# How TensorE matmuls and transposes are handed to the Tile scheduler in a two-layer hybrid-attention step

A Trainium2 kernel in Tile, reviewed for correctness before it was run.

## The reference

~~~python
import jax, jax.numpy as jnp
from jax import lax
import numpy as np
D_MODEL = 1024
BATCH = 1
SEQ = 512
DEPTH = 2
DEC_BATCH = 8
DEC_SEQ = 16
PAST_LEN = 512
CHUNK = 64
Q_BLOCK = 128
EPS = 1e-6
A_CHUNK = 128
A_GROUPS = 4
A_GROUP_DIM = 128
A_HALF = A_GROUPS * A_GROUP_DIM
B_HEADS = 8
B_KV_HEADS = 2
B_HEAD_DIM = 64
B_TOPK_MAX = 256
IDX_HEADS = 8
IDX_DIM = 32
C_HEADS = 8
C_HEAD_DIM = 64
N_BRANCH = 3
D_FF = ((8 * D_MODEL // 3 + 255) // 256) * 256
PLE_DIM = 256
IN_COLS = (2 * A_HALF + (B_HEADS + 2 * B_KV_HEADS) * B_HEAD_DIM + IDX_HEADS * IDX_DIM + IDX_DIM
           + IDX_HEADS + 3 * C_HEADS * C_HEAD_DIM + N_BRANCH * D_MODEL)
kernel_name = 'hybrid_gmlp_dsa_stickbreak_stream_step'
def rms_norm(x, g):
    xf = x.astype(jnp.float32)
    y = xf * lax.rsqrt(jnp.mean(xf * xf, axis=-1, keepdims=True) + EPS)
    return (y * g.astype(jnp.float32)).astype(x.dtype)
def split_columns(z):
    sizes = (A_HALF, A_HALF, B_HEADS * B_HEAD_DIM, B_KV_HEADS * B_HEAD_DIM, B_KV_HEADS * B_HEAD_DIM,
             IDX_HEADS * IDX_DIM, IDX_DIM, IDX_HEADS, C_HEADS * C_HEAD_DIM, C_HEADS * C_HEAD_DIM,
             C_HEADS * C_HEAD_DIM, N_BRANCH * D_MODEL)
    offs, acc = [], 0
    for s in sizes[:-1]:
        acc += s
        offs.append(acc)
    return jnp.split(z, offs, axis=-1)
def to_blocks(a):
    b, s = a.shape[:2]
    return a.reshape(b, s // Q_BLOCK, Q_BLOCK, *a.shape[2:]).swapaxes(0, 1)
def from_blocks(o):
    nb, b, qb = o.shape[:3]
    return o.swapaxes(0, 1).reshape(b, nb * qb, *o.shape[3:])
def gmlp_spatial(u, v, ws, bias):
    b, t, _ = v.shape
    nc = -(-t // A_CHUNK)
    vp = jnp.pad(v, ((0, 0), (0, nc * A_CHUNK - t), (0, 0)))
    vp = vp.reshape(b, nc, A_CHUNK, A_GROUPS, A_GROUP_DIM)
    i = jnp.arange(A_CHUNK)
    mask = (i[None, :] // CHUNK) <= (i[:, None] // CHUNK)
    wm = jnp.where(mask[None], ws, 0)
    mixed = jnp.einsum('gij,bcjgd->bcigd', wm, vp) + bias.T[None, None, :, :, None]
    mixed = mixed.reshape(b, nc * A_CHUNK, A_HALF)[:, :t]
    return u * mixed
def dsa_attend(q, qi, wi, q_pos, k, v, ki, k_pos, topk):
    f32 = jnp.float32
    b, nq = q.shape[:2]
    dots = jnp.einsum('bqhe,ble->bqhl', qi.astype(f32), ki.astype(f32)) * (IDX_DIM ** -0.5)
    score = jnp.einsum('bqhl,bqh->bql', jax.nn.relu(dots), wi.astype(f32))
    admissible = (k_pos[None, :] // CHUNK) <= (q_pos[:, None] // CHUNK)
    score = jnp.where(admissible[None], score, -jnp.inf)
    _, idx = lax.top_k(score, topk)
    valid = (k_pos[idx] // CHUNK) <= (q_pos // CHUNK)[None, :, None]
    gather = jax.vmap(lambda a, ix: a[ix])
    k_sel = gather(k, idx).astype(f32)
    v_sel = gather(v, idx).astype(f32)
    qg = q.reshape(b, nq, B_KV_HEADS, B_HEADS // B_KV_HEADS, B_HEAD_DIM).astype(f32)
    logits = jnp.einsum('bqhgd,bqnhd->bqhgn', qg, k_sel) * (B_HEAD_DIM ** -0.5)
    logits = jnp.where(valid[:, :, None, None, :], logits, -jnp.inf)
    probs = jax.nn.softmax(logits, axis=-1)
    o = jnp.einsum('bqhgn,bqnhd->bqhgd', probs, v_sel)
    return o.reshape(b, nq, B_HEADS * B_HEAD_DIM).astype(q.dtype)
def dsa_prompt(q, qi, wi, k, v, ki):
    s = q.shape[1]
    topk = min(B_TOPK_MAX, s // 4)
    pos = jnp.arange(s)
    def blk(args):
        qb, qib, wib, pb = args
        return dsa_attend(qb, qib, wib, pb, k, v, ki, pos, topk)
    out = lax.map(blk, (to_blocks(q), to_blocks(qi), to_blocks(wi), pos.reshape(s // Q_BLOCK, Q_BLOCK)))
    return from_blocks(out)
def stick_breaking(q, q_pos, k, v, k_pos):
    f32 = jnp.float32
    b, nq = q.shape[:2]
    z = jnp.einsum('bqhd,blhd->bhql', q.astype(f32), k.astype(f32)) * (C_HEAD_DIM ** -0.5)
    mask = k_pos[None, :] < q_pos[:, None]
    log_stay = jnp.where(mask, jax.nn.log_sigmoid(-z), 0.0)
    after = lax.cumsum(log_stay, axis=3, reverse=True) - log_stay
    w = jnp.where(mask, jnp.exp(jax.nn.log_sigmoid(z) + after), 0.0)
    o = jnp.einsum('bhql,blhd->bqhd', w, v.astype(f32))
    return o.reshape(b, nq, C_HEADS * C_HEAD_DIM).astype(q.dtype)
def stick_prompt(q, k, v):
    s = q.shape[1]
    pos = jnp.arange(s)
    def blk(args):
        qb, pb = args
        return stick_breaking(qb, pb, k, v, pos)
    out = lax.map(blk, (to_blocks(q), pos.reshape(s // Q_BLOCK, Q_BLOCK)))
    return from_blocks(out)
def mix_projections(x, prm):
    bsz, t, _ = x.shape
    h = rms_norm(x, prm['norm_mix'])
    au, av, bq, bk, bv, iq, ik, iw, cq, ck, cv, gl = split_columns(h @ prm['w_in'])
    au = jax.nn.gelu(au)
    av = rms_norm(jax.nn.gelu(av), prm['a_vnorm'])
    bq = rms_norm(bq.reshape(bsz, t, B_HEADS, B_HEAD_DIM), prm['b_qnorm'])
    bk = rms_norm(bk.reshape(bsz, t, B_KV_HEADS, B_HEAD_DIM), prm['b_knorm'])
    bv = bv.reshape(bsz, t, B_KV_HEADS, B_HEAD_DIM)
    iq = iq.reshape(bsz, t, IDX_HEADS, IDX_DIM)
    iw = iw * (IDX_HEADS ** -0.5)
    cq = cq.reshape(bsz, t, C_HEADS, C_HEAD_DIM)
    ck = ck.reshape(bsz, t, C_HEADS, C_HEAD_DIM)
    cv = cv.reshape(bsz, t, C_HEADS, C_HEAD_DIM)
    gates = jax.nn.sigmoid(gl + prm['gate_bias']).reshape(bsz, t, N_BRANCH, D_MODEL)
    return au, av, bq, bk, bv, iq, ik, iw, cq, ck, cv, gates
def run_layer(x, p, prm, past):
    au, av, bq, bk, bv, iq, ik, iw, cq, ck, cv, gates = mix_projections(x, prm)
    oa = gmlp_spatial(au, av, prm['a_ws'], prm['a_bias'])
    if past is None:
        ob = dsa_prompt(bq, iq, iw, bk, bv, ik)
        oc = stick_prompt(cq, ck, cv)
    else:
        pbk, pbv, pik, pck, pcv = past
        t = x.shape[1]
        n_past = pbk.shape[1]
        n_keys = n_past + t
        k_pos = jnp.arange(n_keys)
        q_pos = n_past + jnp.arange(t)
        ob = dsa_attend(bq, iq, iw, q_pos,
                        jnp.concatenate([pbk, bk], axis=1), jnp.concatenate([pbv, bv], axis=1),
                        jnp.concatenate([pik, ik], axis=1), k_pos, min(B_TOPK_MAX, n_keys // 4))
        oc = stick_breaking(cq, q_pos, jnp.concatenate([pck, ck], axis=1),
                            jnp.concatenate([pcv, cv], axis=1), k_pos)
    merged = (gates[:, :, 0] * (oa @ prm['w_br_a']) + gates[:, :, 1] * (ob @ prm['w_br_b'])
              + gates[:, :, 2] * (oc @ prm['w_br_c']))
    x = x + merged @ prm['w_out']
    hf = rms_norm(x, prm['norm_ffn'])
    g, up = jnp.split(hf @ prm['w_ffn_in'], 2, axis=-1)
    x = x + (jax.nn.silu(g) * up) @ prm['w_ffn_out']
    ple_gate = jax.nn.sigmoid(rms_norm(x, prm['norm_ple']) @ prm['w_ple_gate'])
    x = x + ple_gate * (p @ prm['w_ple_proj'])
    return x, (bk, bv, ik, ck, cv, av)
def stack_layers(states, i):
    return jnp.stack([s[i] for s in states])
def setup_inputs(seed: int = 0) -> dict:
    key = jax.random.key(seed)
    ks = jax.random.split(key, 32)
    def nrm(k, shape, scale=1.0):
        return jax.random.normal(k, shape, jnp.float32) * scale
    def gain(k, shape):
        return 1.0 + nrm(k, shape, 0.01)
    return {
        'x_prompt': nrm(ks[0], (BATCH, SEQ, D_MODEL)),
        'x_sample': nrm(ks[1], (DEC_BATCH, DEC_SEQ, D_MODEL)),
        'cache_b_k': nrm(ks[2], (DEPTH, DEC_BATCH, PAST_LEN, B_KV_HEADS, B_HEAD_DIM)),
        'cache_b_v': nrm(ks[3], (DEPTH, DEC_BATCH, PAST_LEN, B_KV_HEADS, B_HEAD_DIM)),
        'cache_b_kidx': nrm(ks[4], (DEPTH, DEC_BATCH, PAST_LEN, IDX_DIM)),
        'cache_c_k': nrm(ks[5], (DEPTH, DEC_BATCH, PAST_LEN, C_HEADS, C_HEAD_DIM)),
        'cache_c_v': nrm(ks[6], (DEPTH, DEC_BATCH, PAST_LEN, C_HEADS, C_HEAD_DIM)),
        'p_prompt': nrm(ks[7], (DEPTH, BATCH, SEQ, PLE_DIM)),
        'p_sample': nrm(ks[8], (DEPTH, DEC_BATCH, DEC_SEQ, PLE_DIM)),
        'norm_mix': gain(ks[9], (DEPTH, D_MODEL)),
        'w_in': nrm(ks[10], (DEPTH, D_MODEL, IN_COLS), D_MODEL ** -0.5),
        'gate_bias': nrm(ks[11], (DEPTH, N_BRANCH * D_MODEL), 0.01),
        'a_vnorm': gain(ks[12], (DEPTH, A_HALF)),
        'a_ws': nrm(ks[13], (DEPTH, A_GROUPS, A_CHUNK, A_CHUNK), A_CHUNK ** -0.5),
        'a_bias': 1.0 + nrm(ks[14], (DEPTH, A_GROUPS, A_CHUNK), 0.1),
        'b_qnorm': gain(ks[15], (DEPTH, B_HEAD_DIM)),
        'b_knorm': gain(ks[16], (DEPTH, B_HEAD_DIM)),
        'w_br_a': nrm(ks[17], (DEPTH, A_HALF, D_MODEL), A_HALF ** -0.5),
        'w_br_b': nrm(ks[18], (DEPTH, B_HEADS * B_HEAD_DIM, D_MODEL), (B_HEADS * B_HEAD_DIM) ** -0.5),
        'w_br_c': nrm(ks[19], (DEPTH, C_HEADS * C_HEAD_DIM, D_MODEL), (C_HEADS * C_HEAD_DIM) ** -0.5),
        'w_out': nrm(ks[20], (DEPTH, D_MODEL, D_MODEL), D_MODEL ** -0.5),
        'norm_ffn': gain(ks[21], (DEPTH, D_MODEL)),
        'w_ffn_in': nrm(ks[22], (DEPTH, D_MODEL, 2 * D_FF), D_MODEL ** -0.5),
        'w_ffn_out': nrm(ks[23], (DEPTH, D_FF, D_MODEL), D_FF ** -0.5),
        'norm_ple': gain(ks[24], (DEPTH, D_MODEL)),
        'w_ple_gate': nrm(ks[25], (DEPTH, D_MODEL, D_MODEL), D_MODEL ** -0.5),
        'w_ple_proj': nrm(ks[26], (DEPTH, PLE_DIM, D_MODEL), PLE_DIM ** -0.5),
    }
def reference(x_prompt, x_sample, cache_b_k, cache_b_v, cache_b_kidx, cache_c_k, cache_c_v,
              p_prompt, p_sample, norm_mix, w_in, gate_bias, a_vnorm, a_ws, a_bias, b_qnorm, b_knorm,
              w_br_a, w_br_b, w_br_c, w_out, norm_ffn, w_ffn_in, w_ffn_out, norm_ple, w_ple_gate,
              w_ple_proj):
    yp, ys = x_prompt, x_sample
    new_p, new_s = [], []
    for l in range(DEPTH):
        prm = {
            'norm_mix': norm_mix[l], 'w_in': w_in[l], 'gate_bias': gate_bias[l],
            'a_vnorm': a_vnorm[l], 'a_ws': a_ws[l], 'a_bias': a_bias[l],
            'b_qnorm': b_qnorm[l], 'b_knorm': b_knorm[l],
            'w_br_a': w_br_a[l], 'w_br_b': w_br_b[l], 'w_br_c': w_br_c[l], 'w_out': w_out[l],
            'norm_ffn': norm_ffn[l], 'w_ffn_in': w_ffn_in[l], 'w_ffn_out': w_ffn_out[l],
            'norm_ple': norm_ple[l], 'w_ple_gate': w_ple_gate[l], 'w_ple_proj': w_ple_proj[l],
        }
        yp, st_p = run_layer(yp, p_prompt[l], prm, None)
        ys, st_s = run_layer(ys, p_sample[l], prm,
                             (cache_b_k[l], cache_b_v[l], cache_b_kidx[l], cache_c_k[l], cache_c_v[l]))
        new_p.append(st_p)
        new_s.append(st_s)
    return (yp, ys,
            stack_layers(new_p, 0), stack_layers(new_p, 1), stack_layers(new_p, 2),
            stack_layers(new_p, 3), stack_layers(new_p, 4),
            stack_layers(new_s, 0), stack_layers(new_s, 1), stack_layers(new_s, 2),
            stack_layers(new_s, 3), stack_layers(new_s, 4), stack_layers(new_s, 5))
_drawn_inputs = setup_inputs
def setup_inputs(seed=0):
    import zlib
    import numpy as np
    out = dict(_drawn_inputs(seed))
    spreads = {}
    factors = {'norm_mix': 4.291,
     'gate_bias': 8.0,
     'a_vnorm': 5.789,
     'b_qnorm': 8.0,
     'b_knorm': 5.454,
     'norm_ffn': 5.736,
     'norm_ple': 8.0}
    for name, (base, spread) in spreads.items():
        noise = np.random.default_rng([zlib.crc32(name.encode()), seed]).standard_normal(out[name].shape)
        drawn = base * np.exp(spread * noise) if base else spread * noise
        out[name] = __import__('jax').numpy.asarray(drawn.astype(out[name].dtype))
    for name, factor in factors.items():
        out[name] = (out[name] * factor).astype(out[name].dtype)
    return out
~~~

## The kernel before

This version passed the check below.

Parts that the change does not touch are left out, as marked.

~~~python
from contextlib import ExitStack
import numpy as np
import concourse.bass as bass
import concourse.bacc as bacc
import concourse.tile as tile
from concourse import mybir
F32 = mybir.dt.float32
F32R = mybir.dt.float32r
BF = mybir.dt.bfloat16
U32 = mybir.dt.uint32
AF = mybir.ActivationFunctionType
OP = mybir.AluOpType
AX = mybir.AxisListType
PSUM = bass.MemoryType.PSUM
L = 2
D = 1024
NP, NS = 512, 128
NT = NP + NS
HN = NT // 2
KD = D // 128
EPS = 1e-6
DFF = 2816
FGROUPS = (8, 8, 6)
PAST = 512
NW = 312
N_IQ, N_IK, N_IW, N_CV, N_BV, N_ALL = 0, 256, 288, 296, 808, 936
NK = PAST + 16
NB = 8
TOPK_P, TOPK_S = 128, 132
NEG = -1e30
INADM = -2e38
TAKEN = -3e38
SIGN = 0x80000000
COL = {}
_o = 0
for _n, _w in (("au", 512), ("av", 512), ("bq", 512), ("bk", 128), ("bv", 128), ("iq", 256), ("ik", 32), ("iw", 8),
               ("cq", 512), ("ck", 512), ("cv", 512), ("ga", 1024), ("gb", 1024), ("gc", 1024)):
    COL[_n] = _o
    _o += _w
def _cols(name, first, n):
    return np.arange(COL[name] + first, COL[name] + first + n)
def _bq_cols(j):
    return np.concatenate([_cols("bq", 64 * j, 64), _cols("bq", 64 * (j + 4), 64)])
def _br_b_rows():
    return np.concatenate([np.r_[64 * j:64 * j + 64, 64 * (j + 4):64 * (j + 4) + 64] for j in range(4)])
def _chunk(w, ks, cols):
    return [(w, k, cols) for k in ks]
ORDER = ("cq0 ck0 av0 cq1 av1 ck1 cq2 au0 au1 ck2 cq3 au2 ck3 au3 "
         "bk0 bq0 ga0 ga1 bq1 ga2 bq2 ga3 ga4 bq3 ga5 ga6 ga7")
def layer_units():
    units = []
    def full(name, arg, w, cols):
        units.append((name, arg, [_chunk(w, range(KD), cols)]))
    def av(j):
        c = _cols("av", 256 * j, 256)
        units.append(("av", j, [_chunk("w_in", range(0, 4), c), _chunk("w_in", range(4, 8), c)]))
    def branch(b, c):
        ch = [_chunk("w_in", range(KD), _cols("g" + b, 128 * c, 128))]
        if c % 2 == 0:
            ch.append([("w_br_" + b, k, np.arange(128 * e, 128 * e + 128)) for e in (c, c + 1) for k in range(4)])
        units.append(("merge_" + b, c, ch))
    nb = np.concatenate([_cols("iq", 0, 256), _cols("ik", 0, 32), _cols("iw", 0, 8), _cols("cv", 0, 512), _cols("bv", 0, 128)])
    for j in range(3):
        c = nb[NW * j:NW * j + NW]
        units.append(("nb", j, [_chunk("w_in", r, c) for r in (range(0, 3), range(3, 6), range(6, 8))]))
    for u in ORDER.split():
        name, j = u[:2], int(u[2])
        if name == "av":
            av(j)
        elif name == "ga":
            branch("a", j)
        elif name == "bq":
            full("bq", j, "w_in", _bq_cols(j))
        else:
            full(name, j, "w_in", _cols(name, 128 * j, 128))
    for b in "cb":
        for c in range(KD):
            branch(b, c)
    for c in range(KD):
        full("out", c, "w_out", np.arange(128 * c, 128 * c + 128))
    m0 = 0
    for gi, n in enumerate(FGROUPS):
        for m in range(n):
            lo = 128 * (m0 + m)
            units.append(("ffn", (gi, m), [_chunk("w_ffn_in", range(KD), np.arange(lo, lo + 128)),
                                          _chunk("w_ffn_in", range(KD), np.arange(DFF + lo, DFF + lo + 128))]))
        for c in range(KD):
            units.append(("ffo", (gi, c), [_chunk("w_ffn_out", range(m0, m0 + n), np.arange(128 * c, 128 * c + 128))]))
        m0 += n
    for c in range(KD):
        ch = [_chunk("w_ple_gate", range(KD), np.arange(128 * c, 128 * c + 128))]
        if c % 4 == 0:
            ch.append([("w_ple_proj", k, np.arange(128 * e, 128 * e + 128)) for e in range(c, c + 4) for k in range(2)])
        units.append(("ple", c, ch))
    return units
UNITS = layer_units()
CHUNKS = [ch for u in UNITS for ch in u[2]]
NCH = len(CHUNKS)
CHW = [sum(len(c) for _, _, c in ch) for ch in CHUNKS]
C_ID, C_CM, C_ADM, C_CMS, C_T, C_BO, C_IND, C_PAR, C_N = 0, 128, 256, 384, 400, 416, 418, 426, 442
G_MIX, G_FFN, G_PLE, G_BIAS, G_Q, G_K, G_N = 0, 8, 16, 24, 48, 49, 50
def constants():
    p = np.arange(128)
    c = np.zeros((128, C_N), np.float32)
    c[:, C_ID:C_ID + 128] = np.eye(128)
    c[:, C_CM:C_CM + 128] = np.where(p[None, :] < p[:, None], 0.0, NEG)
    c[:, C_ADM:C_ADM + 128] = np.where((p[:, None] < 64) & (p[None, :] >= 64), NEG, 0.0)
    t = np.arange(16)
    c[:, C_CMS:C_CMS + 16] = np.where(t[None, :] < (p % 16)[:, None], 0.0, NEG)
    c[:, C_T:C_T + 16] = (p % 16)[:, None] == t[None, :]
    c[:64, C_BO] = 1.0
    c[64:, C_BO + 1] = 1.0
    c[:, C_IND:C_IND + 8] = (p // 16)[:, None] == np.arange(8)[None, :]
    c[:, C_PAR:C_PAR + 8] = np.arange(8) % 2 == 0
    c[:, C_PAR + 8:C_PAR + 16] = np.arange(8) % 2 == 1
    return c
ND, NQ, NTP = 4, 1, 2
LAG, LOAD1, LOAD4, START = 1.2, 3.5, 8.0, 2.5
PAIRED = (("c", 0), ("c", 1), ("c", 2), ("c", 3), ("b", 0), ("b", 1), ("b", 2), ("b", 3), "bs")
LO_POOL = (18, 37)
def body(tc, A):
    nc = tc.nc
    with ExitStack() as ex:
        cst = ex.enter_context(tc.tile_pool(name="cst", bufs=1))
        big = ex.enter_context(tc.tile_pool(name="big", bufs=1))
        wp = ex.enter_context(tc.tile_pool(name="wp", bufs=3))
        wk = ex.enter_context(tc.tile_pool(name="wk", bufs=2))
        sm = ex.enter_context(tc.tile_pool(name="sm", bufs=4))
        ps = ex.enter_context(tc.tile_pool(name="ps", bufs=1, space=PSUM))
        K = Net(tc, A, cst, big, wp, wk, sm, ps)
        for l in range(L):
            K.layer(l)
class Task:
    def __init__(self, kind, gen, due):
        self.kind, self.gen, self.due, self.held, self.past = kind, gen, due, False, False
class Net:
    def __init__(self, tc, A, cst, big, wp, wk, sm, ps):
        nc = tc.nc
        self.tc, self.nc, self.A = tc, nc, A
        self.cst, self.big, self.wp, self.wk, self.sm, self.ps = cst, big, wp, wk, sm, ps
        self.con = con = cst.tile([128, C_N], F32, name="con")
        self.ident = con[:, C_ID:C_ID + 128]
        self.cmask = con[:, C_CM:C_CM + 128]
        self.adm = con[:, C_ADM:C_ADM + 128]
        self.gcol = []
        for l in range(L):
            g = cst.tile([128, G_N], F32, name=f"gcol{l}")
            (nc.gpsimd if l else nc.sync).dma_start(g, A["cols"][l])
            self.gcol.append(g)
        self.ones = cst.tile([128, 1], F32, name="ones")
        nc.vector.memset(self.ones, 1.0)
        self.zero = cst.tile([128, 1], F32, name="zero")
        nc.vector.memset(self.zero, 0.0)
        self.half = cst.tile([128, 16], F32, name="half")
        nc.vector.memset(self.half, -0.5)
        self.T, self.qk_free, self.tp_due = 0.0, 0.0, [0.0, 0.0]
        self.n_loaded = 0
        self.ready = []
        self.later = []
        self.x = big.tile([128, KD, NT], F32, tag="m20", name="x0")
        self.load_chunk(3, lambda k: nc.sync.dma_start(self.x[:, k], A["xT"][:, k]))
        nc.sync.dma_start(con, A["con"])
        for k in range(3, KD):
            if k in (3, 6):
                self.load_chunk()
            nc.sync.dma_start(self.x[:, k], A["xT"][:, k])
    def load_chunk(self, pieces=1, also=None):
        nc, i = self.nc, self.n_loaded
        self.n_loaded += 1
        w = CHW[i % NCH] // pieces
        raw = self.wp.tile([128, 1024], F32, tag="raw", name=f"raw{i}", bufs=2)
        hi = self.wp.tile([128, 1024], F32R, tag="hi", name=f"hi{i}")
        lo = self.wp.tile([128, 1024], F32R, tag="lo", name=f"lo{i}")
        low = nc.gpsimd if LO_POOL[0] <= i % NCH < LO_POOL[1] else nc.vector
        for p in range(pieces):
            c = slice(w * p, w * p + w)
            nc.sync.dma_start(raw[:, c], self.A["w"][i // NCH, i % NCH, :, c])
            if also:
                also(p)
            def split(c=c):
                nc.scalar.activation(hi[:, c], raw[:, c], AF.Copy)
                low.tensor_tensor(lo[:, c], raw[:, c], hi[:, c].bitcast(F32), op=OP.subtract)
            if p:
                self.later.append(split)
            else:
                split()
        self.ready.append((hi, lo))
    def next_chunk(self):
        while len(self.ready) < 3 and self.n_loaded < L * NCH:
            self.load_chunk()
        return self.ready.pop(0)
    def rows(self, ch, first, n, rh, rl, both=False):
        nc = self.nc
        pt = [self.ps.tile([128, 512], F32, tag="d", name="pd", bufs=ND) for _ in range(2)]
        hi, lo = ch
        def one(h, k):
            sl = slice(HN * h, HN * h + HN)
            ws = slice(128 * (first + k), 128 * (first + k) + 128)
            for i, (a, b) in enumerate(((hi, rh), (hi, rl), (lo, rh))):
                self.mm(pt[h][:, :HN], a[:, ws], b[:, k, sl], start=(k == 0 and i == 0), stop=(k == n - 1 and i == 2))
        for u in range(2 * n):
            one(u % 2, u // 2) if both else one(u // n, u % n)
            if u % 2 == 1 and u < 2 * n - 1:
                self.pump()
        return pt
    def token_tiles(self, ch, width, spec, xh, xl):
        nc = self.nc
        for t in range(5):
            pt = self.ps.tile([128, 512], F32, tag="d", name="pn", bufs=ND)
            i = 0
            for (hi, lo), ks in zip(ch, spec):
                for kk, k in enumerate(ks):
                    ws = slice(width * kk, width * kk + width)
                    xt = slice(128 * t, 128 * t + 128)
                    for a, b in ((xh, hi), (xl, hi), (xh, lo)):
                        self.mm(pt[:, :width], a[:, k, xt], b[:, ws], start=(i == 0), stop=(i == 3 * KD - 1))
                        i += 1
                    if i in (9, 18):
                        self.pump()
            yield t, pt
            self.pump()
    def mm(self, out, a, b, start=True, stop=True):
        n, m = b.free_size(), a.free_size()
        self.T += (0.0075 + 0.00044 * n if a.dtype == F32R else 2 * max(0.112, 0.00084 * n) * (0.5 if m <= 64 else 1))
        self.tc.keep_in_program_order(self.nc.tensor.matmul(out, a, b, start=start, stop=stop))
    def split(self, hi, lo, src):
        self.nc.scalar.activation(hi, src, AF.Copy)
        self.nc.vector.tensor_tensor(lo, src, hi.bitcast(F32), op=OP.subtract)
    def transpose(self, out, src):
        self.T += 0.11
        self.tc.keep_in_program_order(self.nc.tensor.transpose(out, src, self.ident))
    def tp(self, name):
        self.tp_due = [self.tp_due[1], self.T + 1.0]
        return self.ps.tile([128, 512], F32, tag="tp", name=name, bufs=NTP)
    def qk2(self, name):
        return self.ps.tile([128, 2, 512], F32, tag="qk", name=name, bufs=NQ)
    def pair(self, pool, tags):
        return [pool.tile([128, KD, NT], F32R, tag=t, name=t, bufs=1) for t in tags]
    def norm(self, x, g0, xh, xl):
        nc, gl = self.nc, self.gl
        acc = self.wk.tile([128, NT], F32, tag="t", name="nacc")
        for k in range(KD):
            if self.later:
                self.later.pop(0)()
            if k == 0:
                sq = acc
            elif k % 2:
                sq = self.wk.tile([128, NT], F32, tag="t2", name="nsq", bufs=1)
            else:
                sq = self.wk.tile([128, NT], F32, tag="t", name="nsq")
            g = gl[:, g0 + k:g0 + k + 1]
            nc.scalar.activation(xh[:, k], x[:, k], AF.Copy, scale=g)
            nc.vector.scalar_tensor_tensor(xl[:, k], x[:, k], g, xh[:, k].bitcast(F32), op0=OP.mult, op1=OP.subtract)
            nc.scalar.activation(sq, x[:, k], AF.Square)
            if k:
                nc.vector.tensor_tensor(acc, acc, sq, op=OP.add)
        cs = self.tp("cs")
        for t in range(5):
            self.mm(cs[:, t:t + 1], acc[:, 128 * t:128 * t + 128], self.ones, start=True, stop=True)
        rsc = self.sm.tile([128, 5], F32, tag="rsc", name="rsc")
        nc.vector.tensor_scalar(rsc, cs[:, :5], 1.0 / D, EPS, op0=OP.mult, op1=OP.add)
        nc.gpsimd.tensor_tensor(rsc, rsc, self.half[:, :5], op=OP.pow)
        self.rsc = rsc
        return xh, xl
    def spread_norm(self):
        nc, rsc = self.nc, self.rsc
        self.rs = rs = self.wk.tile([128, NT], F32, tag="rs", name="rs", bufs=1)
        b0, b1 = self.spread(lambda t: rsc[:, t:t + 1].to_broadcast([128, 128]))
        nc.scalar.activation(rs[:, :512], b0, AF.Copy)
        nc.scalar.activation(rs[:, 512:], b1[:, :128], AF.Copy)
    def spread(self, col):
        b0, b1 = self.tp("sp0"), self.tp("sp1")
        for t in range(5):
            o = b0[:, 128 * t:128 * t + 128] if t < 4 else b1[:, :128]
            self.mm(o, col(t), self.ident, start=True, stop=True)
        return b0, b1
    def scaled(self, pt, dst, n0=0):
        for h in range(2):
            sl = slice(HN * h, HN * h + HN)
            self.nc.vector.tensor_tensor(dst[:, sl], pt[h][:, :HN], self.rs[:, sl], op=OP.mult)
    def prompt_part(self, pt, dst, mul=1.0):
        rs = self.rs
        for p, sl in ((pt[0][:, :HN], slice(0, HN)), (pt[1][:, :NP - HN], slice(HN, NP))):
            self.nc.vector.scalar_tensor_tensor(dst[:, sl], p, mul, rs[:, sl], op0=OP.mult, op1=OP.mult)
    def layer(self, l):
        self.l, self.gl = l, self.gcol[l]
        self.S = S = {}
        self.sc, self.si = [], []
        self.busy = False
        self.mh = self.norm(self.x, G_MIX, *self.pair(self.big, ("xh", "xl")))
        if l:
            for k in range(KD):
                self.nc.gpsimd.dma_start(self.A["xs"][:, k], self.x[:, k])
        phase = ExitStack()
        self.at = phase.enter_context(self.tc.tile_pool(name=f"at{l}", bufs=2))
        for name, arg, chunks in UNITS:
            if name == "out" and arg == 0:
                phase.close()
                phase = ExitStack()
                self.at = phase.enter_context(self.tc.tile_pool(name=f"ff{l}", bufs=2))
            ch = [self.next_chunk() for _ in chunks]
            getattr(self, "u_" + name)(arg, ch)
            self.pump()
        phase.close()
        self.x = S["x"]
    def new_keys(self, wn, tag, heads, values, ot):
        nc = self.nc
        p = self.tp("nk")
        self.transpose(p[:, :128], wn)
        r = self.at.tile([128, 8, NB, 16], F32, tag=tag, name="nkr", bufs=1)
        nc.vector.tensor_tensor(r, p[:, :128].rearrange("p (h t) -> p h t", h=8)[:, :, None, :].to_broadcast([128, 8, NB, 16]),
                                self.con[:, C_IND:C_IND + 8][:, None, :, None].to_broadcast([128, 8, NB, 16]), op=OP.mult)
        yield LAG * 1.7
        av = self.tp("nka")
        for j in range(4):
            for s in range(2):
                self.mm(av[64 * s:64 * s + 64, 128 * j:128 * j + 128], values(j, s),
                                 r[:, heads(j, s)].rearrange("p b t -> p (b t)"), start=True, stop=True)
        nc.vector.tensor_tensor(ot, ot, av.rearrange("p (j n) -> p j n", j=4), op=OP.add)
    def batch_rows(self, b):
        t = self.at.tile([128, 8, 16], BF, tag="es", name="es", bufs=1)
        nc, con = self.nc, self.con
        nc.gpsimd.tensor_scalar(t, con[:, C_T:C_T + 16][:, None, :].to_broadcast([128, 8, 16]),
                                con[:, C_IND + b:C_IND + b + 1], None, op0=OP.mult)
        return t.rearrange("p h t -> p (h t)")
    def pump(self):
        if self.busy:
            return
        self.busy = True
        for q in (self.sc, self.si):
            going = True
            while going:
                going = False
                for i, t in enumerate(q[:2]):
                    if t.due <= self.T and (i == 0 or t.kind == q[0].kind and t.kind in PAIRED and q[0].past and not t.held):
                        self.step(q, t)
                        going = True
                        break
        self.busy = False
    def step(self, q, t):
        self.T = max(self.T, t.due)
        try:
            wait = next(t.gen)
        except StopIteration:
            q.remove(t)
            return
        t.held = isinstance(wait, tuple)
        t.past |= t.held
        t.due = self.T + (wait[0] if t.held else wait)
    def until(self, q, *names):
        while any(t.kind in names for t in q):
            self.step(q, q[0])
    def add(self, q, kind, gen):
        q.append(Task(kind, gen, self.T + START))
    def room(self, n):
        while self.T < sorted(self.tp_due)[n - 1]:
            yield sorted(self.tp_due)[n - 1] - self.T
    def logits_room(self, held):
        while self.T < self.qk_free:
            yield self.qk_free - self.T
        self.qk_free = self.T + held
    def u_nb(self, j, ch):
        nc, S, A, l = self.nc, self.S, self.A, self.l
        if j == 0:
            ib = self.at.tile([128, 5 * NW + 1024], F32, tag="oh", name="ib", bufs=1)
            S["nat"] = ib[:, 0:5 * NW].rearrange("p (t n) -> p t n", t=5)
            S["iqbd"] = ib[:, 5 * NW:].rearrange("p (j b n) -> p j b n", j=2, b=NB)
            nc.gpsimd.memset(ib[:, 5 * NW:], 0.0)
            S["ikr"] = self.at.tile([128, 128], F32, tag="mbs", name="ikr", bufs=1)
            ir = self.at.tile([128, 1536], F32R, tag="ol", name="ir", bufs=1)
            S["kst"] = ir[:, 0:512]
            S["qst"] = ir[:, 512:].rearrange("p (h n) -> p h n", h=8)
            S["v4"] = self.at.tile([128, 640], F32, tag="v4", name="v4", bufs=1)
        v4 = S["v4"]
        c0 = NW * j
        for t, pt in self.token_tiles(ch, NW, (range(0, 3), range(3, 6), range(6, 8)), *self.mh):
            if j == 0:
                o = S["nat"][:, t]
            elif t < 4:
                o = self.wk.tile([128, NW], F32, tag="t2", name="nbt", bufs=1)
            else:
                o = v4[:, c0 - N_CV:c0 - N_CV + NW]
            nc.scalar.activation(o, pt[:, :NW], AF.Copy, scale=self.rsc[:, t:t + 1])
            nc.sync.dma_start(A["o_nb"][l, t, :, c0:c0 + NW], o)
        if j == 0:
            self.spread_norm()
            nc.gpsimd.tensor_copy(v4[:, 0:NW - N_CV], S["nat"][:, 4, N_CV:NW])
            self.add(self.si, "ip", self.index_prompt())
            self.add(self.si, "is", self.index_sample())
    def vpair(self, first, m):
        vt = self.at.tile([128, 4, 128], F32, tag="vp" + m, name="vp", bufs=1)
        self.nc.sync.dma_start(vt, self.A["o_nb"][self.l, 0:4, :, first:first + 128].rearrange("t p n -> p t n"))
        return vt
    def u_av(self, j, ch):
        nc, S, l = self.nc, self.S, self.l
        if j == 0:
            va = self.big.tile([128, 5120], F32, tag="m20", name="va")
            S["v"] = va[:, :2560].rearrange("p (t n) -> p t n", t=5)
            S["au"] = va[:, 2560:].rearrange("p (g n) -> p g n", g=4)
            S["vss"] = self.sm.tile([128, 2, 5], F32, tag="vss", name="vss", bufs=1)
        v, vss = S["v"], S["vss"]
        for t, pt in self.token_tiles(ch, 256, (range(0, 4), range(4, 8)), *self.mh):
            cs = slice(256 * j, 256 * j + 256)
            nc.scalar.activation(v[:, t, cs], pt[:, :256], AF.Gelu_apprx_tanh, scale=self.rsc[:, t:t + 1])
            sq = self.wk.tile([128, 256], F32, tag="t2", name="vsq", bufs=1)
            nc.scalar.activation(sq, v[:, t, cs], AF.Square, accum_out=vss[:, j, t:t + 1])
        if j == 1:
            ws = self.at.tile([128, 2, 4, 128], F32, tag="bqbd", name="ws", bufs=1)
            nc.sync.dma_start(ws.rearrange("p a g n -> p (a g n)"), self.A["gm"][l, :, 0:1024])
            bias = self.at.tile([128, 4, 128], F32, tag="otb", name="gbias", bufs=1)
            nc.sync.dma_start(bias.rearrange("p g n -> p (g n)"), self.A["gm"][l, :, 1024:1536])
            vg = self.wk.tile([128, 512], F32, tag="t2", name="vgain", bufs=1)
            nc.sync.dma_start(vg, self.A["gm"][l, :, 1536:2048])
            S["ws"], S["bias"] = ws, bias
            rv = self.sm.tile([128, 5], F32, tag="rv", name="rv", bufs=1)
            nc.vector.tensor_tensor(rv, vss[:, 0], vss[:, 1], op=OP.add)
            nc.vector.tensor_scalar(rv, rv, 1.0 / 512, EPS, op0=OP.mult, op1=OP.add)
            nc.gpsimd.tensor_tensor(rv, rv, self.half[:, :5], op=OP.pow)
            for t in range(5):
                nc.vector.scalar_tensor_tensor(v[:, t], v[:, t], rv[:, t:t + 1], vg, op0=OP.mult, op1=OP.mult)
            nc.gpsimd.dma_start(self.A["o_av"][l], v[:, 4])
    def u_au(self, g, ch):
        nc, S = self.nc, self.S
        pt = self.rows(ch[0], 0, KD, *self.mh)
        au = S["au"][:, g]
        self.scaled(pt, au)
        nc.scalar.activation(au, au, AF.Gelu_apprx_tanh)
        v, ws, bias = S["v"], S["ws"], S["bias"]
        p0, p1 = self.tp("gm0"), self.tp("gm1")
        gs = slice(128 * g, 128 * g + 128)
        for c in range(4):
            self.mm(p0[:, 128 * c:128 * c + 128], v[:, c, gs], ws[:, 0, g], start=True, stop=True)
        self.mm(p1[:, :128], v[:, 4, gs], ws[:, 1, g], start=True, stop=True)
        t = self.wk.tile([128, NT], F32, tag="t", name="gmt")
# ... lines 435 to 440 left out
    def bdt(self, tag):
        t = self.at.tile([128, 1024], F32, tag=tag, name=tag, bufs=1)
        self.nc.gpsimd.memset(t, 0.0)
        return t
    def u_cq(self, j, ch):
        nc, S, rs = self.nc, self.S, self.rs
        if j == 0:
            S["cqbd"] = self.bdt("cqbd").rearrange("p (j b n) -> p j b n", j=4, b=NB)
            S["cks"] = self.at.tile([128, 4, 128], F32, tag="cks", name="cks", bufs=1)
        pt = self.rows(ch[0], 0, KD, *self.mh, both=(j == 0))
        z = self.wk.tile([128, NT], F32, tag="t", name="cqz")
# ... lines 452 to 460 left out
    def stack_q(self, z):
        nc = self.nc
        q = self.at.tile([128, 2, NP], F32R, tag="qs", name="qs")
# ... lines 464 to 468 left out
    def stack_k(self, z):
        nc = self.nc
        k = self.at.tile([128, 2, NP], F32R, tag="kst", name="ks", bufs=1)
        kl = self.at.tile([128, 2, NP], F32R, tag="klo", name="kl", bufs=1)
# ... lines 473 to 485 left out
    def u_ck(self, j, ch):
        nc, S, rs, l = self.nc, self.S, self.rs, self.l
        pt = self.rows(ch[0], 0, KD, *self.mh)
        k = self.wk.tile([128, NT], F32, tag="t", name="ckz")[:, :NP]
# ... lines 490 to 500 left out
    def head_rms(self, sq, dst, div):
# ... lines 502 to 506 left out
        r = self.sm.tile([128, 10], F32, tag="hr", name="hr")
# ... lines 508 to 510 left out
    def u_bk(self, j, ch):
        nc, S = self.nc, self.S
        pt = self.rows(ch[0], 0, KD, *self.mh)
        z = self.wk.tile([128, NT], F32, tag="t", name="bkz")
        self.scaled(pt, z)
        sq = self.wk.tile([128, NT], F32, tag="t2", name="hsq", bufs=1)
        nc.scalar.activation(sq, z, AF.Square)
        r = self.sm.tile([128, 5, 2], F32, tag="rk", name="rk", bufs=1)
        self.head_rms(sq, r, 64)
        S["bkz"], S["rk"] = z, r
    def key_norm(self):
        nc, S, l, gl = self.nc, self.S, self.l, self.gl
        z, r = S["bkz"], S["rk"]
        rb = self.wk.tile([128, 5, 2, 64], F32, tag="t2", name="hrb", bufs=1)
# ... lines 525 to 527 left out
        ks = self.at.tile([128, NS], F32, tag="bks", name="bks", bufs=1)
# ... lines 529 to 535 left out
    def u_bq(self, j, ch):
        nc, S, rs, gl = self.nc, self.S, self.rs, self.gl
        if j == 0:
            S["bqbd"] = self.bdt("bqbd").rearrange("p (b n) -> p b n", b=NB)
            S["bvp"] = self.vpair(N_BV, "b")
            S["rq"] = self.sm.tile([128, 5, 4, 2], F32, tag="rq", name="rq", bufs=1)
# ... lines 542 to 547 left out
        z = self.wk.tile([128, NT], F32, tag="t", name="bqz")
# ... lines 549 to 556 left out
        sq = self.wk.tile([128, NT], F32, tag="t2", name="hsq", bufs=1)
# ... lines 558 to 564 left out
    def reload(self, br):
        src = []
        for j in range(4):
            if br == "a":
                t = self.S["au"][:, j]
            else:
                tag = ("lb", "lb", "g", "g")[j] if br == "b" else ("g", "g", "cqbd", "cks")[j]
                t = self.at.tile([128, NT], F32, tag=tag, name="ot", bufs=2 if tag in ("lb", "g") else 1)
                self.nc.sync.dma_start(t, self.A["s_o" + br][self.l, :, j])
            src.append(t)
        return src
    def branch_in(self, br, src):
        o = [self.at.tile([128, 4, NT], F32R, tag=t, name=t + br, bufs=1) for t in ("oh", "ol")]
        for j in range(4):
            self.split(o[0][:, j], o[1][:, j], src[j])
        self.S["o"] = o
    def merge(self, br, c, ch):
        nc, S = self.nc, self.S
        if c == 0:
            q, last = {"a": (self.si, ("ip", "is")), "c": (self.sc, ("cs",)), "b": (self.si, ("b0", "bs", "b1"))}[br]
            self.until(q, *last)
            src = self.reload(br)
        pt = self.rows(ch[0], 0, KD, *self.mh)
        g = self.wk.tile([128, NT], F32, tag="t", name="gt")
# ... lines 589 to 591 left out
        if c == 0:
            self.branch_in(br, src)
            if br == "a":
                S["mg"] = self.big.tile([128, KD, NT], F32, tag="m20", name="mg")
# ... lines 596 to 612 left out
    def u_out(self, c, ch):
        S = self.S
        if c == 0:
# ... lines 616 to 619 left out
            S["x"] = self.big.tile([128, KD, NT], F32, tag="m20", name="x")
            src = self.A["xs"] if self.l else self.A["xT"]
            for k in range(KD):
                self.nc.gpsimd.dma_start(S["x"][:, k], src[:, k])
        self.addx(c, self.rows(ch[0], 0, KD, *S["m"], both=(c == 0)))
    def addx(self, c, pt):
# ... lines 626 to 629 left out
    def u_ffn(self, a, ch):
# ... lines 631 to 640 left out
        g = self.wk.tile([128, NT], F32, tag="t", name="fg")
# ... lines 642 to 644 left out
        u = self.wk.tile([128, NT], F32, tag="t2", name="fu", bufs=1)
# ... lines 646 to 651 left out
    def u_ple(self, c, ch):
        nc, S, l = self.nc, self.S, self.l
        if c == 0:
            S["fx"] = self.norm(S["x"], G_PLE, *self.pair(self.at, ("fh", "fl")))
            pb = self.at.tile([128, 2, 2, NT], F32R, tag="pb", name="pb", bufs=1)
            for k in range(2):
                pr = self.at.tile([128, NT], F32, tag="lb", name="pr")
# ... lines 659 to 666 left out
        g = self.wk.tile([128, NT], F32, tag="t", name="pg")
# ... lines 668 to 677 left out
    def topk(self, sc, n, k):
        nc = self.nc
        m8 = self.sm.tile([128, 8], F32, tag="m8", name="m8")
# ... lines 681 to 686 left out
    def index_prompt(self):
        nc, S, wk = self.nc, self.S, self.wk
        nat, kst, qst, iqbd, ikr = S["nat"], S["kst"], S["qst"], S["iqbd"], S["ikr"]
        iw = self.sm.tile([128, 5, 8], F32, tag="iw", name="iw", bufs=1)
        nc.vector.tensor_scalar(iw, nat[:, :, N_IW:N_IW + 8], 1.0 / 16, None, op0=OP.mult)
        kr = self.at.tile([128, 5, 4, 32], F32, tag="lb", name="kr")
# ... lines 693 to 704 left out
        for i in range(1, 4):
            n = 128 * (i + 1)
            qr = self.at.tile([128, 8, 4, 32], F32, tag="lb", name="qr")
# ... lines 708 to 718 left out
            sc = self.at.tile([128, NK], F32, tag="sc", name="sc", bufs=1)
            for hp in range(4):
                yield from self.logits_room(LAG * (0.4 + 1.7e-3 * n))
                qk = self.qk2("ix")
                r = self.at.tile([128, 2, 512], F32, tag="lb", name="ixr")
# ... lines 724 to 738 left out
            mb = self.at.tile([128, n], BF, tag=f"mb{i}", name=f"mb{i}", bufs=1)
            nc.vector.tensor_scalar(mb, sc[:, :n], TAKEN, NEG, op0=OP.not_equal, op1=OP.mult)
            S["mb"][i] = mb
        iws = self.at.tile([128, 2, 128], F32, tag="iws", name="iws", bufs=1)
        ia = self.at.tile([128, 8, 16], F32, tag="osb", name="iwa", bufs=1)
# ... lines 744 to 761 left out
    def index_sample(self):
        nc, S, wk, l = self.nc, self.S, self.wk, self.l
        iqbd, ikr, iws = S["iqbd"], S["ikr"], S["iws"]
        sc = self.at.tile([128, NK], F32, tag="sc", name="scs", bufs=1)
        kx = self.past("ka", self.A["kidx"][l, 0])
        yield LOAD1
        for b in range(NB):
# ... lines 769 to 779 left out
            r = self.at.tile([128, 2, 264], F32, tag="lb", name="ixsr")
# ... lines 781 to 797 left out
        mbs = self.at.tile([128, NK], BF, tag="mbs", name="mbs", bufs=1)
# ... lines 799 to 801 left out
    def past(self, tag, src):
        t = self.at.tile([128, NK], F32, tag=tag, name=tag, bufs=4 if tag == "kc" else 1)
        self.nc.sync.dma_start(t[:, :PAST], src)
        return t
    def turn(self, src, n, m):
        nc = self.nc
        wT = self.at.tile([128, 4, 128], F32, tag="wT" + m, name="wT")
        p = self.tp("tpw")
        for k in range(n):
            self.transpose(p[:, 128 * k:128 * k + 128], src(k))
        nc.scalar.activation(wT[:, :n], p[:, :128 * n].rearrange("p (k n) -> p k n", n=128), AF.Copy)
        return wT
    def av_prompt(self, w, vt, o, j, i, m):
# ... lines 815 to 819 left out
        ot = self.at.tile([128, 128], F32, tag="os" + m, name="ots", bufs=1)
# ... lines 821 to 830 left out
    def stick_prompt(self, j, i, q, k, vt):
# ... lines 832 to 837 left out
        g = self.at.tile([128, 2, 513], F32, tag="g", name="cg")
# ... lines 839 to 848 left out
    def stick_sample(self):
# ... lines 850 to 854 left out
        ot = self.at.tile([128, 4, NS], F32, tag="otc", name="otc", bufs=1)
        wn = self.at.tile([128, NS], F32, tag="wnc", name="wn", bufs=1)
        for b in range(NB):
# ... lines 858 to 870 left out
            g = self.at.tile([128, NK + 1], F32, tag="g", name="cgs")
# ... lines 872 to 891 left out
            at = self.at.tile([128, 128], F32, tag="osc", name="at", bufs=1)
# ... lines 893 to 905 left out
    def dsa_prompt(self, j, i, q):
# ... lines 907 to 911 left out
        lg = self.at.tile([128, 2, 512], F32, tag="lb", name="blg")[:, :, :n]
        st = self.sm.tile([128, 3, 2], F32, tag="st", name="st")
# ... lines 914 to 927 left out
    def dsa_sample(self):
# ... lines 929 to 935 left out
        def first():
            ra = self.at.tile([128, 2, 4, 16], F32, tag="osb", name="ra", bufs=1)
# ... lines 938 to 945 left out
            d["r2"] = self.sm.tile([128, 8], F32, tag="r2", name="r2", bufs=1)
            nc.vector.tensor_copy(d["r2"], p[:, :8])
            d["ot"] = self.at.tile([128, 4, NS], F32, tag="otb", name="otb", bufs=1)
            d["wn"] = self.at.tile([128, NS], F32, tag="iws", name="wn", bufs=1)
# ... lines 950 to 957 left out
    def dsa_batch(self, b, d, keys, values):
# ... lines 959 to 974 left out
        st = self.sm.tile([128, 3], F32, tag="st", name="sts")
        lg = self.at.tile([128, NK], F32, tag="lb", name="blgs")
# ... lines 977 to 998 left out
def host(inputs):
# ... lines 1000 to 1019 left out
    cols[:, :, G_Q] = np.tile(f["b_qnorm"], (1, 2))
    cols[:, :, G_K] = np.tile(f["b_knorm"], (1, 2))
# ... lines 1022 to 1031 left out
    a["kidx"] = np.tile(f["cache_b_kidx"].transpose(0, 1, 3, 2), (1, 1, 4, 1))
# ... lines 1033 to 1038 left out
OUT_SHAPES = {"o_y": (128, KD, NT), "o_bk": (L, 128, NT), "o_ck": (L, 4, 128, NT), "o_nb": (L, 5, 128, N_ALL),
              "o_av": (L, 128, 512)}
SCRATCH = {"xs": (128, KD, NT), "s_ob": (L, 128, 4, NT), "s_oc": (L, 128, 4, NT)}
# ... lines 1042 to 1055 left out
def build(arrays):
    nc = bacc.Bacc("TRN2", target_bir_lowering=False, num_devices=1)
    A = {}
    for n, v in arrays.items():
        A[n] = nc.dram_tensor(n, v.shape, mybir.dt.from_np(v.dtype), kind="ExternalInput").ap()
    for n, s in OUT_SHAPES.items():
        A[n] = nc.dram_tensor(n, s, F32, kind="ExternalOutput").ap()
    for n, s in SCRATCH.items():
        A[n] = nc.dram_tensor(n, s, F32, kind="Internal").ap()
# ... lines 1065 to 1074 left out
~~~

## The change

Every matmul and transpose goes through the helpers `mm` and `transpose`, which also advance the cost clock `self.T` that decides when `pump` interleaves attention tasks with the dense projections. The new version issues these instructions plainly, without pinning them to the order of the trace. The Tile scheduler may then fill TensorE gaps with any ready matmul, using its own dependency tracking and slot allocation. Operands, start/stop flags and tile pools stay the same.

~~~diff
--- before.py
+++ after.py
@@ -221,15 +221,15 @@
             self.pump()
     def mm(self, out, a, b, start=True, stop=True):
         n, m = b.free_size(), a.free_size()
         self.T += (0.0075 + 0.00044 * n if a.dtype == F32R else 2 * max(0.112, 0.00084 * n) * (0.5 if m <= 64 else 1))
-        self.tc.keep_in_program_order(self.nc.tensor.matmul(out, a, b, start=start, stop=stop))
+        self.nc.tensor.matmul(out, a, b, start=start, stop=stop)
     def split(self, hi, lo, src):
         self.nc.scalar.activation(hi, src, AF.Copy)
         self.nc.vector.tensor_tensor(lo, src, hi.bitcast(F32), op=OP.subtract)
     def transpose(self, out, src):
         self.T += 0.11
-        self.tc.keep_in_program_order(self.nc.tensor.transpose(out, src, self.ident))
+        self.nc.tensor.transpose(out, src, self.ident)
     def tp(self, name):
         self.tp_due = [self.tp_due[1], self.T + 1.0]
         return self.ps.tile([128, 512], F32, tag="tp", name=name, bufs=NTP)
     def qk2(self, name):
~~~

## The check

The check is the build for the chip, then a run in the instruction-level simulator with its race detector on. The run must end, and the outputs must be finite and agree with the reference within bounds. The ways it can end:

A. it passes
B. a data race: two accesses to the same memory (SBUF, PSUM or DRAM) that nothing orders, a PSUM bank conflict among them
C. a semaphore race: a wait that different increments can meet, or an increment or clear that is not ordered with a wait and can change what the wait sees
D. deadlock or hang: instructions wait on each other for ever, whether the build finds the cycle, the simulator stops, or the run times out
E. NaN or inf turns up in an output or on the way
F. wrong values: finite, but they differ from the reference by more than the check allows
G. a read of memory that was never written or still holds another tile's data, or an access out of bounds
H. the build refuses the kernel: no space, an operand or instruction that the hardware rules do not allow, or a check of the builder such as low-precision accumulation
I. the chip stops the program with an error

## The review, before the run

The diff removes only ordering edges between TensorE instructions. `self.T` is still advanced as before, so `pump` makes the same decisions and the trace is the same instruction list. The question is what relied on those edges.

**PSUM accumulation groups (highest risk).** A start matmul clears the written-bits of its whole bank on the quadrants it writes (the Trainium skill, "PSUM — Partial Sum Buffer"). A foreign start in the middle of a group would therefore destroy a sum.
- Banks: tag `d` has 4, `tp` has 2, and `qk` is one tile of 2 banks. That is 8 of 8, and each `[128, 512]` F32 tile fills exactly one bank, so different tiles never share one.
- `rows`: each `pt[h]` holds one group of 3·n matmuls on one region. The `both=True` interleave runs across two tiles, hence two banks.
- `token_tiles`: one group of 24 matmuls per `pn`, all writing `pt[:, :width]`. Write-after-write on the same bytes keeps start first and stop last.
- `cs`, `spread`, the `u_au` products and `new_keys` put several column ranges in one bank, but every matmul there is `start=True, stop=True`. Order between them does not affect the data.
- The attention-value sums sit partly in omitted lines. If two multi-matmul groups share a bank there, the bank-level tracking within a tensor must keep them in trace order. Within one tile, Tile keeps two same-bank TensorE instructions in queue order, so this should hold.

**Slot deadlock.** The trace does over-subscribe slots. `u_nb` takes three chunks before its first matmul. The second and third `next_chunk()` load two more, so five `hi` tiles are traced against `bufs=3` before c0 is used. The kernel therefore depends on reordering, which deserves a real check.
- First writes within one tag keep trace order in both versions, and slots are separate per tag.
- The old schedule is one complete order that satisfies every data dependency and every slot count. Under the new rules, take the instruction that comes earliest in that old order and has not yet run.
- All its predecessors in that order have run. Only tiles earlier in its tag can hold its slots, and those the old schedule had released by then have no accessor left. The instruction can proceed.
- Removing edges therefore cannot create a slot cycle.
- Concretely, c3 needs c0 free. c0 frees after the t=4 matmuls of unit 0, which need only c0 to c2 and a `d` slot freed by the t=0 evacuation.
- Merge units hold one `w_br` chunk over two units, which leaves two slots for the gate chunks.

**SBUF reuse.** `hi`/`lo` release depends on all their matmul readers, wherever those are scheduled. The `xh`/`xl`, `oh`/`ol`, `kst`, `lb` and `g` reuses are tracked the same way. The old edges linked only TensorE to TensorE, and Tile adds the waits against ACT, DVE or DMA from its own dependency tracking, after the order is chosen.

**Semaphores.** There are no manual waits or increments in the lines shown. Tile assigns ticks and waits after the order is chosen, so the counts fit the new order. TensorE matmuls complete in issue order on the chip (the Trainium skill, "TensorE: Matmul & The Clock Gate").

**DRAM scratch.** `o_nb`, `s_ob`, `s_oc` and `xs` are written and read by DMA. TensorE order was never their only guard.

**Uninitialised reads.** The `iqbd`, `cqbd` and `bqbd` memsets precede their users as tracked writes. The deferred `self.later` splits write `hi`/`lo` before the matmuls that read them, as before.

**Numerics.** Each group sums in the same order, so the values, and with them the top-k choices, should be unchanged. `LAG`, `room` and `logits_room` only place instructions in the trace. If they become inaccurate, the cost is time and not correctness.

**Build rules.** Shapes, dtypes, pools and operands are unchanged.

Least trusted place: the omitted sample attention-value sums, if groups on disjoint columns of one bank are interleaved. Second is a scheduler corner around the over-subscribed `hi`/`lo` slots.

A 0.81, B 0.02, C 0.01, D 0.08, E 0.01, F 0.05, G 0.01, H 0.01, I 0.00

Forecast: A.

## The result

The version passed the check. It also gave the right result on a Trainium2 chip.

## An earlier try

An earlier version of this change deadlocked:

~~~text
DeadlockException: Deadlock detected!
Tile cg_1097 (needed by I-1099, InstMemset from kernel.py::858) is waiting for a slot of tag 'g' of pool 'at0' (bufs=2); all of that tag's slots are held by cg_1038, cg_998.
Tile es_4965 (needed by I-4966, InstTensorScalarPtr from kernel.py::339) is waiting for a slot of tag 'es' (without tag= or offset=, a tile's tag is its name) of pool 'at0' (bufs=1); all of that tag's slots are held by es_4896.
Tile bqbd_2826 (needed by I-2827, InstMemset from kernel.py::460) is waiting for a slot of tag 'bqbd' (without tag= or offset=, a tile's tag is its name) of pool 'at0' (bufs=1); all of that tag's slots are held by ws_1546.
Tile ka_2136 (needed by I-2137, InstDMACopy from kernel.py::821) is waiting for a slot of tag 'ka' (without tag= or offset=, a tile's tag is its name) of pool 'at0' (bufs=1); all of that tag's slots are held by ka_2026.
Tile kv_2212 (needed by I-2213, InstDMACopy from kernel.py::821) is waiting for a slot of tag 'kv' (without tag= or offset=, a tile's tag is its name) of pool 'at0' (bufs=1); all of that tag's slots are held by kv_2070.
[cut]
~~~

From that version to this one:

~~~diff
--- before.py
+++ after.py
@@ -109,51 +109,39 @@
     c[:, C_CMS:C_CMS + 16] = np.where(t[None, :] < (p % 16)[:, None], 0.0, NEG)
     c[:, C_T:C_T + 16] = (p % 16)[:, None] == t[None, :]
     c[:64, C_BO] = 1.0
     c[64:, C_BO + 1] = 1.0
     c[:, C_IND:C_IND + 8] = (p // 16)[:, None] == np.arange(8)[None, :]
     c[:, C_PAR:C_PAR + 8] = np.arange(8) % 2 == 0
     c[:, C_PAR + 8:C_PAR + 16] = np.arange(8) % 2 == 1
     return c
 ND, NQ, NTP = 4, 1, 2
-LAG, LOAD1, LOAD4, START, RAW = 1.2, 3.5, 8.0, 2.5, 5.0
+LAG, LOAD1, LOAD4, START = 1.2, 3.5, 8.0, 2.5
 PAIRED = (("c", 0), ("c", 1), ("c", 2), ("c", 3), ("b", 0), ("b", 1), ("b", 2), ("b", 3), "bs")
 LO_POOL = (18, 37)
 def body(tc, A):
     nc = tc.nc
     with ExitStack() as ex:
         cst = ex.enter_context(tc.tile_pool(name="cst", bufs=1))
         big = ex.enter_context(tc.tile_pool(name="big", bufs=1))
         wp = ex.enter_context(tc.tile_pool(name="wp", bufs=3))
         wk = ex.enter_context(tc.tile_pool(name="wk", bufs=2))
         sm = ex.enter_context(tc.tile_pool(name="sm", bufs=4))
         ps = ex.enter_context(tc.tile_pool(name="ps", bufs=1, space=PSUM))
         K = Net(tc, A, cst, big, wp, wk, sm, ps)
         for l in range(L):
             K.layer(l)
 class Task:
     def __init__(self, kind, gen, due):
         self.kind, self.gen, self.due, self.held, self.past = kind, gen, due, False, False
-class Ordered:
-    def __init__(self, tc, engine):
-        self.tc, self.engine = tc, engine
-    def __getattr__(self, op):
-        f = getattr(self.engine, op)
-        def call(*args, **kw):
-            return self.tc.keep_in_program_order(f(*args, **kw))
-        return call
-class Engines:
-    def __init__(self, tc):
-        self.tensor, self.vector, self.scalar = (Ordered(tc, e) for e in (tc.nc.tensor, tc.nc.vector, tc.nc.scalar))
-        self.gpsimd, self.sync = tc.nc.gpsimd, tc.nc.sync
 class Net:
     def __init__(self, tc, A, cst, big, wp, wk, sm, ps):
-        nc = Engines(tc)
+        nc = tc.nc
         self.tc, self.nc, self.A = tc, nc, A
         self.cst, self.big, self.wp, self.wk, self.sm, self.ps = cst, big, wp, wk, sm, ps
         self.con = con = cst.tile([128, C_N], F32, name="con")
         self.ident = con[:, C_ID:C_ID + 128]
         self.cmask = con[:, C_CM:C_CM + 128]
         self.adm = con[:, C_ADM:C_ADM + 128]
         self.gcol = []
         for l in range(L):
             g = cst.tile([128, G_N], F32, name=f"gcol{l}")
@@ -186,31 +174,27 @@
         low = nc.gpsimd if LO_POOL[0] <= i % NCH < LO_POOL[1] else nc.vector
         for p in range(pieces):
             c = slice(w * p, w * p + w)
             nc.sync.dma_start(raw[:, c], self.A["w"][i // NCH, i % NCH, :, c])
             if also:
                 also(p)
             def split(c=c):
                 nc.scalar.activation(hi[:, c], raw[:, c], AF.Copy)
                 low.tensor_tensor(lo[:, c], raw[:, c], hi[:, c].bitcast(F32), op=OP.subtract)
-            self.later.append((i, self.T + RAW, split))
-        self.ready.append((i, hi, lo))
-    def split_due(self, i=-1):
-        while self.later and (self.later[0][1] <= self.T or self.later[0][0] <= i):
-            self.later.pop(0)[2]()
+            if p:
+                self.later.append(split)
+            else:
+                split()
+        self.ready.append((hi, lo))
     def next_chunk(self):
         while len(self.ready) < 3 and self.n_loaded < L * NCH:
-            if self.n_loaded > 1:
-                self.split_due(self.n_loaded - 2)
             self.load_chunk()
-        i, hi, lo = self.ready.pop(0)
-        self.split_due(i)
-        return hi, lo
+        return self.ready.pop(0)
     def rows(self, ch, first, n, rh, rl, both=False):
         nc = self.nc
         pt = [self.ps.tile([128, 512], F32, tag="d", name="pd", bufs=ND) for _ in range(2)]
         hi, lo = ch
         def one(h, k):
             sl = slice(HN * h, HN * h + HN)
             ws = slice(128 * (first + k), 128 * (first + k) + 128)
             for i, (a, b) in enumerate(((hi, rh), (hi, rl), (lo, rh))):
                 self.mm(pt[h][:, :HN], a[:, ws], b[:, k, sl], start=(k == 0 and i == 0), stop=(k == n - 1 and i == 2))
@@ -251,19 +235,19 @@
     def qk2(self, name):
         return self.ps.tile([128, 2, 512], F32, tag="qk", name=name, bufs=NQ)
     def pair(self, pool, tags):
         return [pool.tile([128, KD, NT], F32R, tag=t, name=t, bufs=1) for t in tags]
     def norm(self, x, g0, xh, xl):
         nc, gl = self.nc, self.gl
         acc = self.wk.tile([128, NT], F32, tag="t", name="nacc")
         for k in range(KD):
             if self.later:
-                self.later.pop(0)[2]()
+                self.later.pop(0)()
             if k == 0:
                 sq = acc
             elif k % 2:
                 sq = self.wk.tile([128, NT], F32, tag="t2", name="nsq", bufs=1)
             else:
                 sq = self.wk.tile([128, NT], F32, tag="t", name="nsq")
             g = gl[:, g0 + k:g0 + k + 1]
             nc.scalar.activation(xh[:, k], x[:, k], AF.Copy, scale=g)
             nc.vector.scalar_tensor_tensor(xl[:, k], x[:, k], g, xh[:, k].bitcast(F32), op0=OP.mult, op1=OP.subtract)
@@ -336,19 +320,18 @@
     def batch_rows(self, b):
         t = self.at.tile([128, 8, 16], BF, tag="es", name="es", bufs=1)
         nc, con = self.nc, self.con
         nc.gpsimd.tensor_scalar(t, con[:, C_T:C_T + 16][:, None, :].to_broadcast([128, 8, 16]),
                                 con[:, C_IND + b:C_IND + b + 1], None, op0=OP.mult)
         return t.rearrange("p h t -> p (h t)")
     def pump(self):
         if self.busy:
             return
-        self.split_due()
         self.busy = True
         for q in (self.sc, self.si):
             going = True
             while going:
                 going = False
                 for i, t in enumerate(q[:2]):
                     if t.due <= self.T and (i == 0 or t.kind == q[0].kind and t.kind in PAIRED and q[0].past and not t.held):
                         self.step(q, t)
                         going = True
~~~

## Which parts matter

Each of these was run through the same check:

- the change without its part at lines 225 to 225 (from `self.tc.keep_in_program_order(self.nc.tensor.matmul(out, a, b, start=s`) of the kernel before: passed the check
- the change without its part at lines 231 to 231 (from `self.tc.keep_in_program_order(self.nc.tensor.transpose(out, src, self.`) of the kernel before: passed the check

## Why

Four settings of the two edited lines passed: both helpers pinned (the kernel before), each helper alone unpinned, and both unpinned. The pins on TensorE were therefore not needed for correctness under this check.

**Accumulation groups.** The Trainium skill, "PSUM — Partial Sum Buffer", says a start matmul clears the written-bits of its whole bank on the quadrants it writes. A start from another group on the same bank and quadrants, inside an open group, would lose a sum.
- The tags take `ND, NQ, NTP = 4, 1, 2`. That is 4 banks of `d`, one two-bank `qk` and 2 of `tp`, 8 in all, so two live tiles never share a bank.
- In `rows` each `pt[h]` holds one group. In `token_tiles` each `pn` holds one group of 24 matmuls on `pt[:, :width]`.
- All members of a group write the same bytes. Tile's write-after-write tracking keeps `start=(i == 0)` first and `stop=(i == 3 * KD - 1)` last.
- `cs`, `spread`, `new_keys` and the visible `u_au` products pack a bank with matmuls that are each `start=True, stop=True`, so nothing there accumulates.

**Slots.** `Net.__init__` loads three chunks. The second and third `next_chunk()` of `nb` 0 each load one more. Five `hi` tiles are thus traced against three slots before the first matmul that reads a chunk.
- The split of chunk 3 must wait for chunk 0, which is free only after its own matmuls of t=4.
- t=4 needs a fifth `d` tile from four slots, so at least one evacuation `nc.scalar.activation(o, pt[:, :NW], AF.Copy, ...)` must run first.
- That evacuation is traced after the split. It may run earlier, because ScalarE is not pinned in either version.
- First writes of a tag stay in trace order, and the old schedule meets every remaining constraint. Under those rules, dropping edges cannot close a slot cycle.

**The slip that would break it.** Pinning ScalarE with these immediate splits would put the split of chunk 3 ahead of every `nb` evacuation, and the circle above would close. That exact form was not run.

The earlier try is the nearest evidence. Its `Engines` wrapper pinned TensorE, VectorE and ScalarE, it delayed the splits by `RAW`, and it deadlocked. In its printout one holder is `ws_1546`, made in `u_av` when `j == 1` under tag `bqbd`. The waiter `bqbd_2826` is made later, in `u_bq` when `j == 0`, since `ORDER` puts `av1` before `bq0`. The later tile waits for the earlier one, whose last visible reader is the `ws[:, 1, g]` matmul of `au3`. That reads as an ordinary wait behind something else that was stuck, though the cut printout does not prove it.

**Pacing.** `tp_due`, `qk_free` and `pump` only choose where a task is traced. Tile's slots and dependencies enforce reuse, so a stale `self.T` could cost time but not values.

**Not settled.** The printout is cut and its shown lines do not close the cycle. The earlier try differs in both pinning and split timing, and neither its VectorE and ScalarE pins nor its delayed splits were run alone. Nothing shows how far the TensorE order really moved, or whether time was gained. The attention-value matmuls of `av_prompt`, `stick_sample` and `dsa_batch` are largely in lines left out, so only the pass covers them.

## On a chip

The result states that this version also gave the right result on a Trainium2 chip, so the values are not left open for that run. What remains open is speed, since no timing is shown. The leftover written-bits that the PSUM skill page describes are harmless for the visible groups, because each opens with `start=True`.

## The review in hindsight

The forecast of A was right. The deciding step was "Removing edges therefore cannot create a slot cycle", built on the passing old schedule as a complete order that still meets every dependency and slot count. The count of five `hi` tiles against three slots was also right, and it showed why the kernel needs reordering.

The PSUM audit narrowed the other main risk by showing one accumulating group per bank in the visible code. The review also noted correctly that the old edges "linked only TensorE to TensorE".

One small weakness is that the DRAM entry says TensorE order "was never their only guard" without quoting a line, although the `xs` and `o_nb` transfers are visible. The stronger reason is that an edge between two matmuls does not by itself order two DMAs.

## What to carry to other kernels

When a change removes program-order pins under Tile, check that every accumulating group has its bank to itself on the quadrants it writes and that its members write the same bytes, so that tracked dependencies alone keep start and stop in place. If the pinned version built and nothing but the pins changed, check the slots by taking its schedule as the witness, with first writes of each tag still in trace order. For slots, adding pins is the riskier direction: where more tiles of a tag are traced than it has slots before the first is read, look for a release that needs an instruction traced later on the engine to be pinned.
